# A change to a kernel

A Trainium2 kernel in raw Bass. Each change is traced through the code before it is run; then its result is given, and at the end why.

## The inputs

From the reference program:

~~~python
D_MODEL = 1024
BATCH = 1
SEQ = 1024
DEPTH = 1
BLOCK = 128
FOX_HEADS = 8
FOX_HD = 64
SWA_HEADS = 8
SWA_KV = 2
SWA_HD = 64
WINDOW = 128
POOL_WINDOWS = (2, 4, 8, 16)
POOL_GROUPS = 4
POOL_GW = 128
POOL_W = POOL_GROUPS * POOL_GW
CONV_W = 512
CONV_K = 31
N_BRANCH = 4
PEER_HEADS = 8
PEER_DQ = 256
N_KEYS = 128
N_EXPERTS = N_KEYS * N_KEYS
PEER_TOPK = 16
PEER_CHUNK = 128
LN_EPS = 1e-5
ALPHA = (2 * DEPTH) ** 0.25
BETA = (8 * DEPTH) ** -0.25
IN_SIZES = (FOX_HEADS * FOX_HD, FOX_HEADS * FOX_HD, FOX_HEADS * FOX_HD, FOX_HEADS,
            SWA_HEADS * SWA_HD, SWA_KV * SWA_HD, SWA_KV * SWA_HD,
            POOL_W, 2 * CONV_W, N_BRANCH * D_MODEL)
D_IN = 3 * FOX_HEADS * FOX_HD + FOX_HEADS + SWA_HEADS * SWA_HD + 2 * SWA_KV * SWA_HD + POOL_W + 2 * CONV_W + N_BRANCH * D_MODEL
kernel_name = "fox_pool_conv_swa_peer_deepnorm_hybrid"
_drawn_inputs = setup_inputs
def setup_inputs(seed: int = 0) -> dict:
    key = jax.random.key(seed)
    ks = jax.random.split(key, 32)
    n = lambda k, shape: jax.random.normal(k, shape, jnp.float32)
    L, D = DEPTH, D_MODEL
    return {
        "x": n(ks[0], (BATCH, SEQ, D)),
        "w_in": n(ks[1], (L, D, D_IN)) * D ** -0.5,
        "b_f": 3.0 + 0.5 * n(ks[2], (L, FOX_HEADS)),
        "swa_sinks": 0.5 * n(ks[3], (L, SWA_HEADS)),
        "pool_w": n(ks[4], (L, POOL_GROUPS, POOL_GW, POOL_GW)) * POOL_GW ** -0.5,
        "pool_scale": 1.0 + 0.1 * n(ks[5], (L, POOL_W)),
        "dw_w": n(ks[6], (L, CONV_K, CONV_W)) * CONV_K ** -0.5,
        "dw_b": 0.02 * n(ks[7], (L, CONV_W)),
        "conv_ln_g": 1.0 + 0.1 * n(ks[8], (L, CONV_W)),
        "conv_ln_b": 0.02 * n(ks[9], (L, CONV_W)),
        "p_fox": n(ks[10], (L, FOX_HEADS * FOX_HD, D)) * (FOX_HEADS * FOX_HD) ** -0.5 * BETA,
        "p_swa": n(ks[11], (L, SWA_HEADS * SWA_HD, D)) * (SWA_HEADS * SWA_HD) ** -0.5 * BETA,
        "p_pool": n(ks[12], (L, POOL_W, D)) * POOL_W ** -0.5 * BETA,
        "p_conv": n(ks[13], (L, CONV_W, D)) * CONV_W ** -0.5 * BETA,
        "w_out": n(ks[14], (L, D, D)) * D ** -0.5 * BETA,
        "ln1_g": 1.0 + 0.1 * n(ks[15], (L, D)),
        "ln1_b": 0.02 * n(ks[16], (L, D)),
        "peer_wq": n(ks[17], (L, D, PEER_HEADS * PEER_DQ)) * D ** -0.5,
        "peer_k1": n(ks[18], (L, N_KEYS, PEER_DQ // 2)) * (PEER_DQ // 2) ** -0.5,
        "peer_k2": n(ks[19], (L, N_KEYS, PEER_DQ // 2)) * (PEER_DQ // 2) ** -0.5,
        "peer_u": n(ks[20], (L, N_EXPERTS, D)) * D ** -0.5,
        "peer_v": n(ks[21], (L, N_EXPERTS, D)) * BETA,
        "ln2_g": 1.0 + 0.1 * n(ks[22], (L, D)),
        "ln2_b": 0.02 * n(ks[23], (L, D)),
    }
def setup_inputs(seed=0):
    import zlib
    import numpy as np
    out = dict(_drawn_inputs(seed))
    spreads = {}
    factors = {'swa_sinks': 3.414, 'dw_b': 3.362, 'conv_ln_b': 4.731, 'ln2_b': 2.923}
    for name, (base, spread) in spreads.items():
        noise = np.random.default_rng([zlib.crc32(name.encode()), seed]).standard_normal(out[name].shape)
        drawn = base * np.exp(spread * noise) if base else spread * noise
        out[name] = __import__('jax').numpy.asarray(drawn.astype(out[name].dtype))
    for name, factor in factors.items():
        out[name] = (out[name] * factor).astype(out[name].dtype)
    return out
~~~

## The kernel

This version passes the check below. Parts that the changes do not touch are left out, as marked.

~~~python
from contextlib import ExitStack
import concourse.bass as bass
from concourse import mybir
import numpy as np
ALU = mybir.AluOpType
ACT = mybir.ActivationFunctionType
AX = mybir.AxisListType
F32 = mybir.dt.float32
F16 = mybir.dt.float16
BF16 = mybir.dt.bfloat16
U32 = mybir.dt.uint32
P = 128
D = 1024
T = 1024
KD = D // P
NCH = T // P
H = 8
# ... lines 18 to 20 left out
TOPK = 16
NKEY = 128
NSEL = H * TOPK
NEXP = NKEY * NKEY
ND = NCH // 2
DT = ND * P
NU = 2
NV = 8
# ... lines 29 to 31 left out
ALPHA = 2.0 ** 0.25
WS = 256.0
# ... lines 34 to 52 left out
def project(nc, ctx, M, A):
    sem = lambda n: ctx.enter_context(nc.semaphore(n))
    Tt, xh, xl, hc, cacc, wf, wh, wl, pa, pb, sq, rs = (
        M[n] for n in "T xh xl hc cacc wf wh wl pa pb sq rs".split())
    ps = M["ps"]
    cv = M["chan"]
    yT_pool, yT_conv = M["yT_pool"], M["yT_conv"]
    w_in = [sem("w_in0"), sem("w_in1")]
# ... lines 61 to 69 left out
        sem(n) for n in "mean_mm centred squared sq_used conv_std normed silu".split())
# ... lines 71 to 81 left out
        for dst, src in M["const_loads"]:
# ... lines 83 to 89 left out
    def _(act):
        def split(b, s):
            act.wait_ge(w_in[s], b * 8 + (16 - 8 * s))
            act.activation(wh[s][:], wf[s][:], ACT.Copy, scale=WS)
            act.activation(wf[s][:], wf[s][:], ACT.Copy, scale=WS).then_inc(w_scaled, 1)
# ... lines 95 to 129 left out
        for b in range(24, B_ALL):
# ... lines 131 to 147 left out
            if b == 28:
# ... lines 149 to 152 left out
                for g in range(4):
                    act.wait_ge(silu, g + 1)
                    act.activation(yT_conv[:, g, :, 0, :], cacc[:, g, :].rearrange("p (a b) -> p a b", a=NCH),
                                   ACT.Copy).then_inc(conv_hi, 1)
# ... lines 157 to 173 left out
    def _(pe):
        def unit(s, half, by_token, first=False):
# ... lines 176 to 190 left out
        def block_of(b, s, by_token, first=False):
            pe.wait_ge(w_ready, b + 1)
            for half in range(2):
                if not first:
                    pe.wait_ge(evac, 2 * b + (half - 3))
                unit(s, half, by_token, first)
# ... lines 197 to 233 left out
        for half in range(2):
# ... lines 235 to 240 left out
    def _(dve):
# ... lines 242 to 249 left out
        for g in range(4):
            dve.wait_ge(sig, g + 1)
            nc.vector.tensor_tensor(hc[:, g, CK - 1:], Tt[:, S_CA + g, :], Tt[:, S_CG + g, :],
                                    ALU.mult).then_inc(h_done, 1)
        dve.wait_ge(h_done, 4)
        dve.wait_ge(c_in, 16 * len(M["const_loads"]))
        with dve.Fori(0, 2) as q:
            for k in range(CK):
                for r in range(2):
# ... lines 259 to 265 left out
                    else:
                        dve.wait_ge(tap, q * (2 * CK) + (2 * k + r - 1))
                        nc.vector.scalar_tensor_tensor(acc, src, w, acc, ALU.mult, ALU.add).then_inc(tap, 1)
        dve.wait_ge(evac, 2 * 12)
        n = 0
        for g in range(4):
# ... lines 272 to 274 left out
            for s in range(g + 1):
                src, dst = bufs[s % 2], bufs[(s + 1) % 2]
                dve.wait_ge(d_pool, n)
                nc.vector.tensor_tensor(dst[:, 16:], src[:, 16:], src[:, 16 - 2 ** s:16 + T - 2 ** s],
                                        ALU.add).then_inc(d_pool, 1)
# ... lines 280 to 282 left out
            nc.vector.tensor_tensor(M["p16"][:], R[:, 16:32], M["rc"][:, g, :], ALU.mult).then_inc(d_pool, 1)
# ... lines 284 to 298 left out
        for g in range(4):
            nc.vector.tensor_tensor(cacc[:, g, :], cacc[:, g, :], rs[:], ALU.mult).then_inc(normed, 1)
# ... lines 301 to 304 left out
        for g in range(4):
            dve.wait_ge(pool_hi, g + 1)
            nc.vector.scalar_tensor_tensor(
                yT_pool[:, g, :, 1, :], ps[:, 4 + 2 * (g % 2):6 + 2 * (g % 2), :].rearrange("p a (b c) -> p (a b) c", b=4),
                cv[:, 3, g:g + 1], yT_pool[:, g, :, 0, :], ALU.mult, ALU.subtract).then_inc(pool_lo, 1)
def attention(nc, ctx, M, A):
    sem = lambda n: ctx.enter_context(nc.semaphore(n))
    Tt, ps = M["T"], M["ps"]
# ... lines 313 to 338 left out
    f_abs, f_exp, f_ln, f_z, f_c = (sem(n) for n in "f_abs f_exp f_ln f_sig f_cum".split())
    cb_mm, cb_done = sem("decay_mm"), sem("decay_copied")
    s_done, s_read, p_done = sem("scores"), sem("scores_read"), sem("probs")
# ... lines 342 to 345 left out
    ws_done, ws_max, ws_exp, ws_den, ws_pv, ws_y = (
        sem(n) for n in "swa_scores swa_max swa_exp swa_den swa_pv swa_y".split())
# ... lines 348 to 351 left out
    def copied(ins, g):
        ins.then_inc(t_copied[g % 2], 1)
# ... lines 354 to 356 left out
    def _(act):
# ... lines 358 to 363 left out
        def copy_group(g):
            kind = groups[g][0]
            bank = ps[:, 4 + g % 2, :]
# ... lines 367 to 374 left out
            elif kind == "y":
                _, j, q = groups[g]
                act.activation(yT_fox[:, j, q, 0, :], bank[:, 0:P], ACT.Copy).then_inc(y_hi, 1)
# ... lines 378 to 384 left out
            else:
                _, n = groups[g]
                act.activation(yT_swa[:, :, n, 0, :], bank.rearrange("p (a b) -> p a b", a=4),
                               ACT.Copy).then_inc(y_hi, 1)
        for i in range(2 * H):
            act.wait_ge(cb_mm, i + 1)
            act.activation(cb[:, i // 2, 512 * (i % 2):512 * (i % 2) + 512], ps[:, 6 + i % 2, :],
                           ACT.Copy).then_inc(cb_done, 1)
        for u in range(NU + 3):
            if u < NU:
                W = (units[u][1] + 1) * P
                act.wait_ge(s_read, u + 1)
                act.activation(sb[u % 3][:, 0:W], sb[u % 3][:, 0:W], ACT.Exp, scale=-1.0,
                               bias=nb[:, u % 4:u % 4 + 1], accum_out=rsum[:, u % 4:u % 4 + 1]).then_inc(p_done, 1)
# ... lines 399 to 403 left out
        def swa_exps(n):
            k0 = P if n == 0 else 0
# ... lines 406 to 423 left out
    def _(pe):
        def scores(u):
# ... lines 426 to 439 left out
        def turn(g):
            group_free(pe, g)
            kind = groups[g][0]
            bank = ps[:, 4 + g % 2, :]
# ... lines 444 to 460 left out
        def values(u):
            j, q, r = units[u]
            for g in fox_groups[u]:
                pe.wait_ge(t_copied[g % 2], g // 2 + 1)
            if u >= 2:
                pe.wait_ge(y_done, u - 1)
            for b in range(q + 1):
                m = pe.matmul(ps[:, 6 + u % 2, 0:HD], pt[u % 2][:, b, :],
                              Tt[:, S_VF + j, b * P + r * HD:b * P + r * HD + HD], start=b == 0, stop=b == q)
            m.then_inc(pv, 1)
# ... lines 471 to 478 left out
        for u in range(NU + 2):
            if u + 1 < NU:
                scores(u + 1)
            if u < NU:
                pe.wait_ge(p_done, u + 1)
# ... lines 484 to 490 left out
        def swa_scores(n):
            k0 = P if n == 0 else 0
# ... lines 493 to 529 left out
    def _(dve):
# ... lines 531 to 540 left out
        nc.vector.tensor_tensor_scan(ft[:], M["ones_t"][:], fz[:], 0.0, ALU.mult, ALU.add).then_inc(f_z, 1)
        dve.wait_ge(f_z, 3)
        nc.vector.tensor_scalar(M["negc"][:], ft[:], -1.0 / SC, None, ALU.mult).then_inc(f_c, 1)
        def copy_group(g):
            kind = groups[g][0]
            bank = ps[:, 4 + g % 2, :]
# ... lines 547 to 554 left out
            elif kind == "y":
                _, j, q = groups[g]
                dve.wait_ge(y_hi, j * NCH + q + 1)
# ... lines 558 to 566 left out
            else:
                _, n = groups[g]
                dve.wait_ge(y_hi, 4 * NCH + n + 1)
                copied(nc.vector.tensor_tensor(yT_swa[:, :, n, 1, :], bank.rearrange("p (a b) -> p a b", a=4),
                                               yT_swa[:, :, n, 0, :], ALU.subtract), g)
        def finish(u):
            j, q, r = units[u]
            dve.wait_ge(p_done, u + 1)
# ... lines 575 to 578 left out
            nc.vector.tensor_scalar(Tt[:, S_QF + j, c:c + HD], ps[:, 6 + u % 2, 0:HD],
                                    rsum[:, u % 4:u % 4 + 1], None, ALU.mult).then_inc(y_done, 1)
        dve.wait_ge(cb_done, 2 * H)
        for u in range(NU + 3):
            if u < NU:
# ... lines 584 to 589 left out
                nc.vector.tensor_tensor_reduce(
                    sb[u % 3][:, 0:W], ps[:, b0:b0 + 2, :].rearrange("p a b -> p (a b)")[:, 0:W],
                    cb[:, 2 * j + r, 0:W], -SC, 3e38, ALU.add, ALU.min, nb[:, u % 4:u % 4 + 1]).then_inc(s_read, 1)
# ... lines 593 to 599 left out
        def swa_max(n):
            k0 = P if n == 0 else 0
# ... lines 602 to 609 left out
            nc.vector.tensor_scalar(M["wnb"][:], M["wnb"][:], -1.0, None, ALU.mult).then_inc(ws_max, 1)
        def swa_finish(n):
            dve.wait_ge(ws_pv, n + 1)
            for r in range(2):
                ins = nc.vector.tensor_tensor(
# ... lines 615 to 618 left out
            ins.then_inc(ws_y, 1)
# ... lines 620 to 638 left out
def merge(nc, ctx, M, A):
    sem = lambda n: ctx.enter_context(nc.semaphore(n))
    Tt, ps, xh, xl, sf, sh, sl, sg, tmp = (M[n] for n in "T ps xh xl sf sh sl sg tmp".split())
# ... lines 642 to 646 left out
    gate_mm, y_mm, gate, product = sem("gate_mm"), sem("y_mm"), sem("gate"), sem("product")
# ... lines 648 to 664 left out
    def _(act):
        def split(i, s):
            act.wait_ge(s_in[s], 8 * i + (16 - 8 * s))
            act.activation(sh[s][:], sf[s][:], ACT.Copy, scale=WS)
            act.activation(sf[s][:], sf[s][:], ACT.Copy, scale=WS).then_inc(scaled, 1)
# ... lines 670 to 715 left out
    def _(dve):
        nc.vector.memset(tmp[0][:], 0.0).then_inc(free, 4)
        for t in range(3):
            dve.wait_ge(first_high, t + 1)
            third = slice(4 * t, 4 * t + 4)
            ins = nc.vector.scalar_tensor_tensor(sl[0][:, third, :], sf[0][:, third, :], WS, sh[0][:, third, :],
                                                 ALU.mult, ALU.subtract)
        ins.then_inc(ready, 1)
        with dve.Fori(0, NQ) as cq:
            for b in range(NB):
                for c in range(NCH):
# ... lines 727 to 730 left out
                    if b == 0:
                        nc.vector.scalar_tensor_tensor(out, ps[:, 4 + c % 4, 0:CW], RWS, sg[c % 4][:],
                                                       ALU.mult, ALU.mult).then_inc(free, 1)
                    else:
                        nc.vector.scalar_tensor_tensor(tmp[c % 2][:], ps[:, 4 + c % 4, 0:CW], RWS, sg[c % 4][:],
                                                       ALU.mult, ALU.mult).then_inc(free, 1)
                        dve.wait_ge(free, i + 5)
                        nc.vector.tensor_tensor(out, out, tmp[c % 2][:], ALU.add)
SEQ = [("m", 0), ("m", 1), ("m", 2), ("x", 0), ("m", 3), ("x", 1), ("m", 4), ("x", 2), ("m", 5), ("x", 3),
       ("m", 6), ("x", 4), ("m", 7), ("x", 5), ("x", 6), ("x", 7)]
M_STEP = {c: i for i, (kind, c) in enumerate(SEQ) if kind == "m"}
X_STEP = {c: i for i, (kind, c) in enumerate(SEQ) if kind == "x"}
# ... lines 743 to 762 stand in the diff
    for n in range(NROW):
        if n == 64:
            last[5], last[6] = 48, 49
        s = min(last, key=lambda k: (last[k], k))
        prev.append(last[s])
        last[s] = n
        count[s] += 1
        slot.append(s)
# ... lines 771 to 834 stand in the diff
    Tt, ps, ident = M["T"], M["ps"], M["ident"]
# ... lines 836 to 844 stand in the diff
    sc = sco[:].rearrange("p (b n) -> p b n", n=NKEY)
    oh = sco[:].rearrange("p (e a) -> p e a", a=16)
    wo = Tt[:, S_WO:S_WO + 8, :].bitcast(F16).rearrange("p k (h c) -> p k h c", h=2)
    wof = [Tt[:, S_WOF + i, :] for i in range(2)]
    wqt = [Tt[:, 10 + i, :] for i in range(2)]
    xin = [Tt[:, 8 + i, :] for i in range(2)]
    x1t = Tt[:, 0:4, :].rearrange("p a (b t) -> p (a b) t", b=2)
    ut = [Tt[:, 4 + i, :].rearrange("p (k e) -> p k e", k=KD) for i in range(NUT)]
# ... lines 853 to 859 stand in the diff
    x1 = [Tt[:, S_X1 + c, :] for c in range(NCH)]
    kt, iota, cand, v16, ix, top, pos, posf = (
        M[n] for n in "kt iota cand v16 ix top pos posf".split())
    idx, gg, hid, pick, pt, gh16 = (M[n] for n in "idx_all gg_all hid_all pick pick_t gh16".split())
# ... lines 864 to 869 left out
    ln_in, keys_in = sem("ln_in"), sem("keys_in")
    wo_high, wo_ready = sem("wo_high"), sem("wo_ready")
    fold_mm, fold_hi, fold_lo = sem("fold_mm"), sem("fold_hi"), sem("fold_lo")
    turned, t_hi, t_lo, mix, summed, normed = (sem(n) for n in "turned t_hi t_lo mix_mm summed normed".split())
    s_mm, s_out, s_stored, x1_stored = (sem(n) for n in "s_mm s_out s_stored x1_stored".split())
    sc_in, sc_free, exp_in, exp_out = (sem(n) for n in "sc_in sc_free exp_in exp_out".split())
# ... lines 876 to 879 left out
    dense_mm, dense_out = sem("dense_turned"), sem("dense_x1t")
    u_in = [sem(f"u_in{i}") for i in range(NUT)]
    h_mm, h_out = sem("h_mm"), sem("h_out")
# ... lines 883 to 894 stand in the diff
        return x1[c]
    @block.sync
    def _(sp):
# ... lines 898 to 903 left out
        sp.dma_start(ln[:], A["ln"][:, 0:2]).then_inc(ln_in, 16)
        sp.dma_start(iota[:], A["iota"]).then_inc(ln_in, 16)
# ... lines 906 to 911 left out
        for i, (kind, c) in enumerate(SEQ):
            if kind == "m":
# ... lines 914 to 916 left out
                if c % 2:
                    sp.wait_ge(normed, c + 1)
                    sp.dma_start(A["x1"][c // 2], x1[c]).then_inc(x1_stored, 16)
            else:
                sp.wait_ge(s_out, 4 * c + 4)
                sp.dma_start(A["scores"][c], stage[:]).then_inc(s_stored, 16)
                if c == 0:
                    sp.wait_ge(s_stored, 16)
                    sp.dma_start(sco[:], A["scores"][0]).then_inc(sc_in, 16)
                elif c == 2:
                    sp.wait_ge(sc_free, 1)
                    sp.dma_start(sco[:], A["scores"][1]).then_inc(sc_in, 16)
        sp.wait_ge(x1_stored, 16 * ND)
        sp.wait_ge(s_stored, 16 * NCH)
        def choice_load(k):
            sp.wait_ge(sc_free, k)
            sp.dma_start(sco[:], A["scores"][CHOICES[k]]).then_inc(sc_in, 16)
        def weights_store(w):
            sp.wait_ge(w_out, 32 * w + 32)
            for a in range(4):
# ... lines 937 to 983 stand in the diff
            sp.dma_start(out[P * c:P * c + P, :], dense[d]).then_inc(stored, 16)
            if d < 2:
                sp.dma_start(again[d], A["x1"][d + 2]).then_inc(again_in, 16)
        sp.wait_ge(stored, 16 * ND)
        sp.wait_ge(sparse_stored, 16 * ND)
        sp.wait_ge(again_in, 16 * ND)
    @block.gpsimd
    def _(pool):
        def finished(g):
            c = 2 * g
            pool.wait_ge(sparse_done, g + 1)
            pool.dma_start(out[P * c:P * c + P, :], x1[c]).then_inc(sparse_stored, 16)
        for n in range(NROW):
            g, r = divmod(n, 2 * NSEL)
            if r == 0:
                pool.wait_ge(chosen, g + 1)
            if n % 4 == 0 and R_PREV[n + 3] >= 0:
                pool.wait_ge(used, max(R_PREV[n:n + 4]) + 1)
            e = r % NSEL
# ... lines 1003 to 1019 stand in the diff
        def turn(i):
            kind, c = SEQ[i]
            if i:
# ... lines 1023 to 1025 left out
            for k in range(KD):
                m = pe.transpose(ps[:, k // 4, P * (k % 4):P * (k % 4) + P], x1[c][:, P * k:P * k + P], ident[:])
# ... lines 1028 to 1069 left out
        for i, (kind, c) in enumerate(SEQ):
            if i + 1 < len(SEQ):
                turn(i + 1)
            (mixed if kind == "m" else scored)(i, c)
        for d in range(ND):
            if d >= 2:
                pe.wait_ge(dense_out, d - 1)
            for k in range(KD):
                m = pe.transpose(ps[:, 2 + 2 * (d % 2) + k // 4, P * (k % 4):P * (k % 4) + P],
                                 x1[2 * d + 1][:, P * k:P * k + P], ident[:])
            m.then_inc(dense_mm, 1)
        pe.wait_ge(dense_out, ND)
        pe.wait_ge(s_out, 4 * NCH)
        def table_block(u):
# ... lines 1084 to 1090 stand in the diff
        def turn_picks(w):
            pe.wait_ge(picked, w + 1)
            if w:
                pe.wait_ge(tri_out, w)
# ... lines 1095 to 1097 left out
        def weight_group(w, q):
            n = 32 * w + q
            pe.wait_ge(a_done, n + 1)
            if n >= 3:
                pe.wait_ge(w_out, n - 2)
            for t in range(4):
                dst = ps[:, 1 + n % 3, P * t:P * t + P]
# ... lines 1105 to 1111 stand in the diff
                if at <= u < at + 16:
                    for q in range(2 * (u - at), 2 * (u - at) + 2):
                        weight_group(w, q)
# ... lines 1115 to 1136 stand in the diff
            act.wait_ge(turned, i + 1)
            if i >= 2:
                kind, c = SEQ[i - 2]
                act.wait_ge(*((mix, c + 1) if kind == "m" else (s_mm, 4 * c + 4)))
            act.activation(hp[i % 2][0], ps[:, 0:2, :].rearrange("p a b -> p (a b)"), ACT.Copy).then_inc(t_hi, 1)
        def exps(k):
            act.wait_ge(exp_in, k + 1)
            act.activation(gx[:], gx[:], ACT.Exp).then_inc(exp_out, 1)
        high(0)
        for b in range(2 * H):
# ... lines 1147 to 1152 left out
            if b < KD:
                if b >= 2:
                    act.wait_ge(wo_in[b % 2], 16 * (b // 2))
                act.activation(wo[:, b, 0, :], wof[b % 2], ACT.Copy, scale=WS).then_inc(wo_high, 1)
# ... lines 1157 to 1175 left out
        def pick_copies(w):
# ... lines 1177 to 1180 left out
            act.activation(pt[:, 0:2, :].rearrange("p a b -> p (a b)"), ps[:, 0, 0:2 * P], ACT.Copy).then_inc(tri_hi, 1)
            act.activation(gh16[:], ps[:, 0, 2 * P:3 * P], ACT.Copy, scale=GS)
            act.activation(pt[:, 2, :], ps[:, 0, 2 * P:3 * P], ACT.Copy, scale=GS).then_inc(tri_hi, 1)
            act.wait_ge(tri_hi, 2 * w + 2)
            act.activation(pt[:, 3, :], gh16[:], ACT.Copy).then_inc(tri_out, 1)
            act.wait_ge(tri_lo, w + 1)
            act.wait_ge(tri_out, w + 1)
        def gated(w, q):
# ... lines 1189 to 1192 left out
            for t in range(4):
                tok = slice(4 * q + t, 4 * q + t + 1)
                act.activation(ah[:, n % 4, t, :], o1[:, n % 4, t, :], ACT.Copy, scale=pt[:, 3, tok])
                ins = act.activation(o1[:, n % 4, t, :], o1[:, n % 4, t, :], ACT.Copy, scale=pt[:, 2, tok])
            ins.then_inc(a_done, 1)
        def weights_out(w, q):
# ... lines 1199 to 1202 left out
            act.activation(wst[:, :, 4 * q:4 * q + 4], ps[:, 1 + n % 3, :].rearrange("p (t i) -> p i t", t=4),
                           ACT.Copy, scale=1.0 / GS).then_inc(w_out, 1)
        def hid_out(g):
            act.wait_ge(used, 2 * NSEL * g + NSEL)
            act.activation(hid[:, g % 2, :], hid[:, g % 2, :], ACT.Gelu).then_inc(hid_gelu, 1)
# ... lines 1208 to 1214 stand in the diff
                    for q in range(2):
                        gated(w, q)
                if at <= u < at + 16:
                    for q in range(2 * (u - at), 2 * (u - at) + 2):
                        weights_out(w, q)
                    for q in range(2 * (u - at) + 2, min(2 * (u - at) + 4, 32)):
                        gated(w, q)
            act.wait_ge(h_mm, u + 1)
            if u >= 4:
                act.wait_ge(h_st[u % 4], 16 * (u // 4))
            act.activation(hout[u % 4], ps[:, 4 + u % 4, :], ACT.Gelu).then_inc(h_out, 1)
# ... lines 1226 to 1262 stand in the diff
        def layer_norm(row):
            gain, shift = ln[:, 0, :], ln[:, 1, :]
            for i in range(2):
                nc.vector.bn_stats(st[:, i, :], row[:, 512 * i:512 * i + 512])
# ... lines 1267 to 1269 left out
            nc.vector.scalar_tensor_tensor(row, row, mv[:, 0:1], gain, ALU.subtract, ALU.mult)
            nc.vector.tensor_scalar(rs[:, 1:2], mv[:, 1:2], EPS, None, ALU.add)
            dve.drain()
            nc.vector.tensor_scalar(rs[:, 2:3].bitcast(U32), rs[:, 1:2].bitcast(U32), 1, None, ALU.logical_shift_right)
            nc.vector.tensor_scalar(rs[:, 1:2], rs[:, 1:2], -0.5, None, ALU.mult)
# ... lines 1275 to 1287 left out
        def first_norm(c):
# ... lines 1289 to 1292 left out
            nc.vector.scalar_tensor_tensor(x1[c], ps[:, 2 + 2 * (c % 2):4 + 2 * (c % 2), :].rearrange("p a b -> p (a b)"),
                                           RWS, xin[c % 2], ALU.mult, ALU.add).then_inc(summed, 1)
            dve.drain()
            layer_norm(x1[c]).then_inc(normed, 1)
        def choose(c, k):
# ... lines 1298 to 1390 left out
            elif k in (129, 132):
                s = (k - 129) // 3
                ins = nc.vector.tensor_reduce(keys_of[:, s, :], oh, AX.X, ALU.add)
                if s:
                    ins.then_inc(sc_free, 1)
# ... lines 1396 to 1411 left out
            elif k == 135:
                dst = pick[:, (c // 2) % 2, 2, :] if c % 2 else gg[:, (c // 2) % 2, :]
                nc.vector.tensor_tensor(dst.rearrange("p (h k) -> p h k", h=H), gx[:].rearrange("p (h k) -> p h k", h=H),
                                        gsum[:].rearrange("p (h o) -> p h o", o=1).to_broadcast([P, H, TOPK]),
                                        ALU.mult).then_inc(picked if c % 2 else chosen, 1)
                dve.drain()
        def onehots(w, q):
            n = 32 * w + q
            if n == 0:
                dve.wait_ge(s_stored, 16 * NCH)
                dve.wait_ge(x1_stored, 16 * ND)
                dve.wait_ge(dense_mm, ND)
            if q == 0:
                dve.wait_ge(tri_hi, 2 * w + 2)
                nc.vector.tensor_tensor(pt[:, 2, :], pt[:, 2, :], gh16[:], ALU.subtract).then_inc(tri_lo, 1)
            if n >= 4:
                dve.wait_ge(w_mm, n - 3)
            keys = iota[:].rearrange("p (o n) -> p o n", o=1).to_broadcast([P, 4, NKEY])
            for f, dst in ((1, o2), (0, o1)):
                ins = nc.vector.tensor_tensor(
                    dst[:, n % 4, :, :],
                    pt[:, f, 4 * q:4 * q + 4].rearrange("p (t o) -> p t o", o=1).to_broadcast([P, 4, NKEY]), keys,
# ... lines 1434 to 1473 stand in the diff
                dve.drain()
            src = ring[R_SLOT[n]]
            dve.wait_ge(landed[R_SLOT[n]], 16 * R_USE[n])
            if r < NSEL:
                nc.vector.tensor_tensor_reduce(src, src, x1[2 * g], 1.0, 0.0, ALU.mult, ALU.add,
                                               hid[:, g % 2, e:e + 1]).then_inc(used, 1)
            elif e < 2:
                nc.vector.tensor_scalar(acc[e], src, hid[:, g % 2, e:e + 1], None, ALU.mult).then_inc(used, 1)
            else:
                dve.wait_ge(used, n - 1)
                nc.vector.scalar_tensor_tensor(acc[e % 2], src, hid[:, g % 2, e:e + 1], acc[e % 2], ALU.mult, ALU.add
                                               ).then_inc(used, 1)
            if r == 2 * NSEL - 1:
                dve.drain()
                nc.vector.tensor_tensor(acc[0], acc[0], acc[1], ALU.add)
# ... lines 1489 to 1498 stand in the diff
            for a in range(2):
                u = 2 * b + a
                dve.wait_ge(fold_hi, u + 1)
                nc.vector.scalar_tensor_tensor(
                    mp[:, 1, 4 * a:4 * a + 4, P * b:P * b + P], ps[:, 4 + u % 4, :].rearrange("p (j n) -> p j n", j=4),
                    WS, mp[:, 0, 4 * a:4 * a + 4, P * b:P * b + P], ALU.mult, ALU.subtract).then_inc(fold_lo, 1)
            if b < KD:
                dve.wait_ge(wo_high, b + 1)
                nc.vector.scalar_tensor_tensor(wo[:, b, 1, :], wof[b % 2], WS, wo[:, b, 0, :], ALU.mult,
                                               ALU.subtract).then_inc(wo_ready, 1)
        for i, (kind, c) in enumerate(SEQ):
# ... lines 1510 to 1516 left out
            if i == X_STEP[2]:
                for k in range(70, NT):
                    choose(0, k)
            for n in range(*D_ROWS.get(i, (0, 0))):
                row(n)
# ... lines 1522 to 1537 stand in the diff
    keep = lambda n, s, d: ctx.enter_context(nc.sbuf_tensor(n, s, d))
    M = {}
    M["T"] = keep("tiles", [P, NSLOT, T], F32)
    M["ps"] = ctx.enter_context(nc.psum_tensor("ps", [P, 8, 512], F32))
# ... lines 1542 to 1544 left out
    def pair_view(ap):
        return ap.bitcast(F16).rearrange("p j (q h c) -> p j q h c", q=NCH, h=2)
    M["yT_fox"] = pair_view(Tt[:, S_QF:S_QF + 4, :])
# ... lines 1548 to 1554 stand in the diff
    with ExitStack() as early:
        sb = lambda n, s, d: early.enter_context(nc.sbuf_tensor(n, s, d))
        M["xh"], M["xl"] = sb("x_hi_t", [P, KD, T], F16), sb("x_lo_t", [P, KD, T], F16)
# ... lines 1558 to 1616 left out
        for n, name, shape, dt in (
                ("kt", "keys_t", [P, 2, NKEY], F32), ("iota", "iota_sb", [P, NKEY], F32),
                ("st", "bn_st", [P, 2, 6], F32), ("mv", "bn_mv", [P, 2], F32), ("rstd", "rstd", [P, 3], F32),
                ("idx_all", "expert_ids", [P, ND, NSEL], U32), ("gg_all", "gates", [P, 2, NSEL], F32),
                ("hid_all", "hidden_sums", [P, 2, NSEL], F32), ("pick", "picks", [P, 2, 3, NSEL], F32),
                ("pick_t", "picks_t", [P, 4, P], F32), ("gh16", "gate_hi", [P, P], F16),
# ... lines 1623 to 1633 left out
def layout(x, w_in, b_f, swa_sinks, pool_w, pool_scale, dw_w, dw_b, conv_ln_g, conv_ln_b,
# ... lines 1635 to 1640 left out
    at = dict(zip(names, zip(np.cumsum([0] + sizes[:-1]), sizes)))
# ... lines 1642 to 1644 left out
    wt = np.concatenate([cols[n] for n in "ca cg po qs qf kf ks vf vs".split()], 1)
# ... lines 1646 to 1649 left out
    def rows(v):
# ... lines 1651 to 1693 left out
    A = {n: nc.dram_tensor(n, a.shape, mybir.dt.from_np(a.dtype), kind="ExternalInput").ap()
         for n, a in arrays.items()}
# ... lines 1696 to 1700 left out
~~~

## The check

Each version is built for the chip and then run in the instruction-level simulator with its race detector on. The run must end, and the outputs must be finite and agree with the reference within bounds. A version can fail by a data race, a semaphore race, a deadlock, NaN or inf, wrong values, a read of memory that it has not written, or a refusal by the build. The simulator fills memory that was never written with NaN and refuses most reads of bytes that still belong to an earlier tile. The race detector takes semaphore waits and drains, with what follows from them, as order. Queue order serves between TensorE's matmuls and transposes, except in the row-tile case below; on another engine it does not order a compute instruction's write after an earlier compute instruction's read, whatever the distance. It also counts as data races, when nothing orders them, two engines on one PSUM bank and 32-partition quadrant, reads included; two matmuls from different row tiles of one tiling mode into one bank and quadrant; and two Pool instructions in which different Q7 cores both read or both write the same 16 partitions, the cores being counted from each operand's start partition. A wait on an engine's compute instruction covers its earlier compute instructions. Most reads of SBUF or PSUM bytes last written under another tensor's name are refused, padding included.

## Change 1, to the kernel above

~~~diff
--- before.py
+++ after.py
@@ -743,20 +743,11 @@
 GS = 4096.0
 ROOT_GUESS = float(0x5F3759DF)
 NROW = 2 * ND * NSEL
-CHOICES = [0, 1, 3, 5, 2, 7, 4, 6]
+CHOICES = [0, 1, 3, 2, 5, 7, 4, 6]
 NT = 136
-WINDOW_AT = [4, 24, 44, 64]
-NPRE = 80
-GB = 8
-NG = NEXP // P // GB
-COMPUTED = [3, 5, 7, 9, 11, 13]
-NPR, NVT, NHT, NUT = 20, 8, 4, 4
-ROW_FUSED = 322
-def block_order():
-    early = iter(range(NPRE))
-    late = iter(range(NPRE, NEXP // P))
-    return [next(late if j // GB in COMPUTED else early) for j in range(NEXP // P)]
-BLOCK = block_order()
+WINDOW_AT = [8, 38, 68, 98]
+NBLK = NEXP // P
+NV, NUT = 6, 4
 def ring_tables():
     last = {s: -1 for s in range(5)}
     slot, use, prev, count = [], [], [], {s: 0 for s in range(7)}
@@ -771,64 +762,42 @@
         use.append(count[s])
     return slot, use, prev
 R_SLOT, R_USE, R_PREV = ring_tables()
-def pass_rows():
-    cost = [41.0 if 1 <= h <= 24 else 27.4 for h in range(2 * NG)]
-    total = sum(cost[:31])
-    rows, at = [], 0.0
-    for h in range(2 * NG + 1):
-        rows.append(int(ROW_FUSED + (NROW - 2 - ROW_FUSED) * min(at / total, 1.0)))
-        at += cost[min(h, 31)]
-    return rows
-PASS_ROW = pass_rows()
-def product_rows():
-    done = 12
-    at = {}
-    for j in range(done):
-        at.setdefault(ROW_FUSED + 2 + 2 * j, []).append(j)
-    for h in range(2 * NG):
-        s, hf = divmod(h, 2)
-        nxt = s + 1 in COMPUTED
-        upto = min(GB * (s + 1) + 6 if nxt and not hf else GB * (s + 2) + (2 if not hf else 4), NEXP // P)
-        a, b = PASS_ROW[h], PASS_ROW[h + 1]
-        new = list(range(done, upto))
-        for i, j in enumerate(new):
-            at.setdefault(max(a + 6 + (b - a - 4) * i // max(len(new), 1), ROW_FUSED + 2 + 2 * j), []).append(j)
-        done = max(done, upto)
-    return at
-PRODUCT_AT = product_rows()
-PRODUCT_ROW = {j: n for n, js in PRODUCT_AT.items() for j in js}
-SUM_AT = {min(PASS_ROW[h + 1] + 5, NROW + h): h for h in range(2 * NG - 1)}
-def prefix_loads(j):
-    return sum(1 for i in range(NHT, j + 1) if i % NHT == j % NHT and BLOCK[i] < NPRE)
-H_LOAD_AT = {}
-for _j in range(NHT, NEXP // P):
-    if BLOCK[_j] < NPRE:
-        H_LOAD_AT.setdefault(min(PRODUCT_ROW[_j - NHT] + 8, NROW - 1), []).append(_j)
-GELU_HID = {g: next(h for h in range(2 * NG) if PASS_ROW[h + 1] > 256 * g + 128 or h == 2 * NG - 1)
-            for g in range(1, ND)}
-FOUR = {320: 4, 520: 6}
-EXP_LATE = {c: next(h for h in range(2 * NG) if PASS_ROW[h + 1] > n + 62) for n, c in FOUR.items()}
-def spread(first, rows, lead=0):
-    n = NT - lead
-    return {first + i: (lead + n * i // rows, lead + n * (i + 1) // rows) for i in range(rows)}
+CHOICE_BLOCKS = {3: (2, 30), 2: (30, 52), 5: (52, 66), 7: (70, 96), 4: (98, 124)}
+def block_rows():
+    rows, at = [], 42.0
+    for u in range(NBLK):
+        rows.append(int(at))
+        pairs = any(w - 1 <= u < w + 15 for w in WINDOW_AT)
+        left = 8.8 if any(w <= u < w + 16 for w in WINDOW_AT) else 7.1
+        left -= 2.8 if pairs else 0.0
+        left -= sum(0.36 * NT / (b - a) for a, b in CHOICE_BLOCKS.values() if a <= u < b)
+        at += max(left, 1.0) / 1.31
+    return rows + [int(at)]
+BLOCK_ROW = block_rows()
+ROW_VALUES = BLOCK_ROW[NBLK]
+def block_of(n):
+    return max(u for u in range(NBLK) if BLOCK_ROW[u] <= n)
+PRODUCT_AT = {}
+for _j in range(NBLK):
+    PRODUCT_AT.setdefault(ROW_VALUES + 2 + (NROW - 26 - ROW_VALUES) * _j // NBLK, []).append(_j)
 def choice_rows():
-    at = {}
-    def put(c, table):
-        for n, (a, b) in table.items():
-            at.setdefault(n, []).append((c, a, b))
-    put(1, spread(3, 38))
-    put(3, spread(44, 38))
-    put(5, spread(114, 38))
-    put(2, spread(184, 24))
-    put(7, spread(210, 36))
-    put(4, spread(320, 62))
-    put(6, spread(520, 62))
-    return at
-CHOICE_AT = choice_rows()
+    at, turn = {}, {}
+    spans = {c: (BLOCK_ROW[a], BLOCK_ROW[b]) for c, (a, b) in CHOICE_BLOCKS.items()}
+    spans[1], spans[6] = (3, 41), (524, 590)
+    for c, (a, b) in spans.items():
+        for i in range(b - a):
+            k0, k1 = NT * i // (b - a), NT * (i + 1) // (b - a)
+            at.setdefault(a + i, []).append((c, k0, k1))
+            if k0 <= 123 < k1:
+                turn[c] = a + i
+    return at, turn
+CHOICE_AT, EXP_ROW = choice_rows()
+EXP_AT = {c: block_of(n) for c, n in EXP_ROW.items() if 42 <= n < ROW_VALUES}
+HID_AT = {g: block_of(2 * NSEL * g + NSEL - 1) for g in range(ND) if 2 * NSEL * g + NSEL <= ROW_VALUES}
 ONEHOT_AT = {}
-for _w, _n in enumerate((42, 112, 182, 252)):
-    for _q in range(32):
-        ONEHOT_AT.setdefault(_n + 2 * _q, []).append((_w, _q))
+for _w, _u in enumerate(WINDOW_AT):
+    for _i in range(16):
+        ONEHOT_AT[BLOCK_ROW[_u - 1 + _i]] = [(_w, 2 * _i), (_w, 2 * _i + 1)]
 D_ROWS = {X_STEP[3]: (0, 8), X_STEP[4]: (8, 16), X_STEP[5]: (16, 24), X_STEP[6]: (24, 32), X_STEP[7]: (32, 40)}
 def ffn(nc, ctx, M, A, out):
     sem = lambda n: ctx.enter_context(nc.semaphore(n))
@@ -836,9 +805,9 @@
     big, hl, ln, stage, sco = (M[n] for n in "big hl ln stage sco".split())
     mp = big[:].bitcast(F16).rearrange("p (h k n) -> p h k n", h=2, k=KD)
     wst = big[:].rearrange("p (i t) -> p i t", t=P)
-    pr = [big[:, DT * j:DT * j + DT] for j in range(NPR)]
-    vt = [big[:, DT * (NPR + j):DT * (NPR + j) + DT] for j in range(NVT)]
-    ht = [big[:, DT * (NPR + NVT + j):DT * (NPR + NVT + j) + DT] for j in range(NHT)]
+    vt = [big[:, D * j:D * j + D] for j in range(NV)]
+    gt, ht, wt = ([big[:, D * NV + DT * (j + o):D * NV + DT * (j + o) + DT] for j in range(k)]
+                  for o, k in ((0, NV), (NV, NV), (2 * NV, 4)))
     hp = [[hl[:, a, b, :] for b in range(2)] for a in range(2)]
     acc = [hl[:, a, :, :].rearrange("p b c -> p (b c)").bitcast(F32) for a in range(2)]
     hout = [ln[:, i // 2, DT * (i % 2):DT * (i % 2) + DT] for i in range(4)]
@@ -853,7 +822,6 @@
     o2 = Tt[:, 17, :].bitcast(F16).rearrange("p (s t n) -> p s t n", s=4, t=4)
     ah = Tt[:, 19, :].bitcast(F16).rearrange("p (s t n) -> p s t n", s=4, t=4)
     o1 = stage[:, 1024:2048].bitcast(F16).rearrange("p (s t n) -> p s t n", s=4, t=4)
-    half_sum = [stage[:, DT * t:DT * t + DT] for t in range(4)]
     dense = [Tt[:, 13 + 2 * d, :] for d in range(ND)]
     again = [sco[:, 0:D], sco[:, D:2 * D]]
     ring = [Tt[:, i, :] for i in (10, 11, 20, 21)] + [M["extra"][:]] + xin
@@ -883,12 +851,9 @@
     h_st = [sem(f"h_stored{i}") for i in range(4)]
     tri_mm, tri_hi, tri_out, tri_lo = (sem(n) for n in "tri_mm tri_hi tri_out tri_lo".split())
     o_done, a_done, w_mm, w_out, w_st = (sem(n) for n in "onehots gated w_mm w_out w_stored".split())
-    w_in = [sem(f"w_in{i}") for i in range(NPR // 4)]
-    v_in = [sem(f"v_in{i}") for i in range(NVT // 2)]
-    h_in = [sem(f"h_in{i}") for i in range(NHT)]
-    h_first = sem("h_first")
+    v_in = [sem(f"v_in{i}") for i in range(NV)]
     sc_late, sparse_stored = sem("sc_late"), sem("sparse_stored")
-    p_done, v_mm, v_out, added = (sem(n) for n in "products v_mm v_out added".split())
+    p_done, v_used = sem("products"), sem("v_used")
     sparse_done, dense_done, again_in, stored = (sem(n) for n in "sparse_done dense_done again_in stored".split())
     block = ctx.enter_context(nc.Block())
     def t_src(c):
@@ -937,47 +902,32 @@
                 sp.dma_start(A["weights"][32 * a:32 * a + 32, :, P * w:P * w + P].rearrange("b e t -> e b t"),
                              wst[:, 32 * a:32 * a + 32, :]).then_inc(w_st, 16)
         choice_load(2)
+        weights_store(0)
         choice_load(3)
-        weights_store(0)
         choice_load(4)
         weights_store(1)
         choice_load(5)
         weights_store(2)
         choice_load(6)
         weights_store(3)
-        def weights_load(j):
-            if j < NEXP // P:
-                sp.dma_start(pr[j % NPR], A["weights"][BLOCK[j]]).then_inc(w_in[j // 4 % (NPR // 4)], 16)
-        def value_load(h, i):
-            if h < 2 * NG:
-                s, hf = divmod(h, 2)
-                sp.dma_start(vt[i], A["v_blocks"][BLOCK[GB * s + i], :, DT * hf:DT * hf + DT]).then_inc(v_in[i // 2], 16)
+        def value_block(j):
+            s = j % NV
+            sp.dma_start(vt[s], A["v_blocks"][j]).then_inc(v_in[s], 16)
+            sp.wait_ge(h_st[j % 4], 16 * (j // 4 + 1))
+            sp.dma_start(ht[s], A["h"][j]).then_inc(v_in[s], 16)
+            sp.dma_start(gt[s], A["weights"][j]).then_inc(v_in[s], 16)
         sp.wait_ge(w_st, 64 * ND)
-        for j in range(4):
-            weights_load(j)
-            b = BLOCK[j]
-            sp.wait_ge(h_st[b % 4], 16 * (b // 4 + 1))
-            sp.dma_start(ht[j], A["h"][b]).then_inc(h_first, 16)
-            value_load(0, j)
-        for j in range(4, GB):
-            weights_load(j)
-            value_load(0, j)
-        for j in range(GB, NPR):
-            weights_load(j)
+        for j in range(NV):
+            value_block(j)
         for i in range(4):
-            sp.wait_ge(h_st[i], 16 * (NPRE // 4))
+            sp.wait_ge(h_st[i], 16 * (NBLK // 4))
         sp.dma_start(ln[:], A["ln"][:, 2:4]).then_inc(ln_in, 16)
-        for h in range(2 * NG):
-            s, hf = divmod(h, 2)
-            for i in range(GB):
-                sp.wait_ge(v_mm, GB * h + i + 1)
-                value_load(h + 1, i)
-                if hf:
-                    weights_load(GB * s + i + NPR)
-            if h == 26:
-                sp.wait_ge(sc_free, NCH)
-                for d in range(2):
-                    sp.dma_start(again[d], A["x1"][d]).then_inc(again_in, 16)
+        for j in range(NV, NBLK):
+            sp.wait_ge(v_used, j - NV + 1)
+            value_block(j)
+        sp.wait_ge(sc_free, NCH)
+        for d in range(2):
+            sp.dma_start(again[d], A["x1"][d]).then_inc(again_in, 16)
         for d in range(ND):
             sp.wait_ge(dense_done, d + 1)
             c = 2 * d + 1
@@ -1003,17 +953,13 @@
             nc.gpsimd.indirect_dma_start(
                 ring[R_SLOT[n]], None, A["u" if r < NSEL else "v"],
                 bass.IndirectOffsetOnAxis(ap=idx[:, g, e:e + 1], axis=0)).then_inc(landed[R_SLOT[n]], 16)
-            if n == 400:
+            if n == 510:
                 pool.wait_ge(sc_free, 7)
                 pool.dma_start(sco[:], A["scores"][CHOICES[7]]).then_inc(sc_late, 16)
             if r == 140 and g > 1:
                 finished(g - 1)
-            if n == 2 * NSEL + NSEL + 20:
+            if n == 610:
                 finished(0)
-            for j in H_LOAD_AT.get(n, ()):
-                b = BLOCK[j]
-                pool.wait_ge(p_done, j - NHT + 1)
-                pool.dma_start(ht[j % NHT], A["h"][b]).then_inc(h_in[j % NHT], 16)
         finished(ND - 1)
     @block.tensor
     def _(pe):
@@ -1084,7 +1030,7 @@
             pe.wait_ge(u_in[u % NUT], 16 * (u // NUT + 1))
             if u >= 4:
                 pe.wait_ge(h_out, u - 3)
-            bank = (4 if u < NPRE else 0) + u % 4
+            bank = 4 + u % 4
             for k in range(KD):
                 m = pe.matmul(ps[:, bank, :], ut[u % NUT][:, k, :], x1t[:, k, :], start=k == 0, stop=k == KD - 1)
             m.then_inc(h_mm, 1)
@@ -1105,7 +1051,7 @@
                 pe.matmul(dst, o2[:, n % 4, t, :], ah[:, n % 4, t, :], start=True, stop=False)
                 m = pe.matmul(dst, o2[:, n % 4, t, :], o1[:, n % 4, t, :], start=False, stop=True)
             m.then_inc(w_mm, 1)
-        for u in range(NPRE):
+        for u in range(NBLK):
             for w, at in enumerate(WINDOW_AT):
                 if u == at - 1:
                     turn_picks(w)
@@ -1115,22 +1061,15 @@
             table_block(u)
         pe.wait_ge(w_out, 32 * ND)
         pe.wait_ge(tri_out, ND)
-        pe.wait_ge(h_out, NPRE)
-        for h in range(2 * NG):
-            s, hf = divmod(h, 2)
-            if h:
-                pe.wait_ge(v_out, 4 * h)
-            for i in range(GB):
-                j = GB * s + i
-                pe.wait_ge(v_in[i // 2], 32 * h + 32)
-                pe.wait_ge(p_done, j + 1)
-                for t in range(ND):
-                    m = pe.matmul(ps[:, 4 + t, :], pr[j % NPR][:, P * t:P * t + P], vt[i], start=i == 0,
-                                  stop=i == GB - 1)
-                m.then_inc(v_mm, 1)
-            if 1 <= h <= 24:
-                for u in range(NPRE + 2 * h - 2, NPRE + 2 * h):
-                    table_block(u)
+        pe.wait_ge(h_out, NBLK)
+        for j in range(NBLK):
+            pe.wait_ge(v_in[j % NV], 48 * (j // NV + 1))
+            pe.wait_ge(p_done, j + 1)
+            for t in range(ND):
+                for half in range(2):
+                    m = pe.matmul(ps[:, 2 * t + half, :], wt[j % 4][:, P * t:P * t + P],
+                                  vt[j % NV][:, DT * half:DT * half + DT], start=j == 0, stop=j == NBLK - 1)
+            m.then_inc(v_used, 1)
     @block.scalar
     def _(act):
         def high(i):
@@ -1208,7 +1147,7 @@
         def next_table(u):
             if u + NUT < NEXP // P:
                 act.dma_start(ut[u % NUT], A["u_t"][u + NUT]).then_inc(u_in[u % NUT], 16)
-        for u in range(NPRE):
+        for u in range(NBLK):
             for w, at in enumerate(WINDOW_AT):
                 if u == at - 1:
                     pick_copies(w)
@@ -1226,37 +1165,17 @@
             next_table(u)
             act.wait_ge(h_out, u + 1)
             act.dma_start(A["h"][u], hout[u % 4]).then_inc(h_st[u % 4], 16)
-            if u == 2:
+            if u == 1:
                 exps(1)
-            if u == 12:
-                exps(2)
-            if u == 26:
-                hid_out(0)
-            if u == 31:
-                exps(3)
-            if u == 48:
-                exps(4)
-            if u == 57:
-                exps(5)
-        for h in range(2 * NG):
-            for c, at in EXP_LATE.items():
-                if at == h:
+            for c, at in EXP_AT.items():
+                if at == u:
                     exps(CHOICES.index(c))
-            for g, at in GELU_HID.items():
-                if at == h:
+            for g, at in HID_AT.items():
+                if at == u:
                     hid_out(g)
-            act.wait_ge(v_mm, GB * h + GB)
-            if h:
-                act.wait_ge(added, h)
-            for t in range(ND):
-                act.activation(half_sum[t], ps[:, 4 + t, :], ACT.Copy).then_inc(v_out, 1)
-            if 1 <= h <= 24:
-                for u in range(NPRE + 2 * h - 2, NPRE + 2 * h):
-                    j = GB * COMPUTED[(u - NPRE) // GB] + (u - NPRE) % GB
-                    act.wait_ge(h_mm, u + 1)
-                    act.wait_ge(p_done, j - NHT + 1)
-                    act.activation(ht[j % NHT], ps[:, u % 4, :], ACT.Gelu).then_inc(h_out, 1)
-                    next_table(u)
+        exps(7)
+        for g in range(len(HID_AT), ND):
+            hid_out(g)
     @block.vector
     def _(dve):
         st, mv, rs = M["st"], M["mv"], M["rstd"]
@@ -1434,40 +1353,24 @@
                     ALU.is_equal)
             ins.then_inc(o_done, 1)
         def product(j):
-            dve.wait_ge(w_in[j // 4 % (NPR // 4)], 64 * (j // NPR + 1))
-            if j < NHT:
-                dve.wait_ge(h_first, 16 * NHT)
-            elif BLOCK[j] < NPRE:
-                dve.wait_ge(h_in[j % NHT], 16 * prefix_loads(j))
-            else:
-                dve.wait_ge(h_out, BLOCK[j] + 1)
-            nc.vector.tensor_tensor(pr[j % NPR], pr[j % NPR], ht[j % NHT], ALU.mult).then_inc(p_done, 1)
-        def add_half(h):
-            s, hf = divmod(h, 2)
-            for t in range(ND):
-                dst = dense[t][:, DT * hf:DT * hf + DT]
-                dve.wait_ge(v_out, 4 * h + t + 1)
-                if s == 0:
-                    ins = nc.vector.tensor_copy(dst, half_sum[t])
-                else:
-                    ins = nc.vector.tensor_tensor(dst, dst, half_sum[t], ALU.add)
-            ins.then_inc(added, 1)
+            s = j % NV
+            dve.wait_ge(v_in[s], 48 * (j // NV + 1))
+            if j >= 4:
+                dve.wait_ge(v_used, j - 3)
+            nc.vector.tensor_tensor(wt[j % 4], gt[s], ht[s], ALU.mult).then_inc(p_done, 1)
         def second_norm(g):
-            if g == 0:
-                dve.wait_ge(ln_in, 48)
+            dve.wait_ge(ln_in, 48)
             layer_norm(x1[2 * g]).then_inc(sparse_done, 1)
         def row(n):
             g, r = divmod(n, 2 * NSEL)
             e = r % NSEL
+            for w, q in ONEHOT_AT.get(n, ()):
+                onehots(w, q)
             for c, a, b in CHOICE_AT.get(n, ()):
                 for k in range(a, b):
                     choose(c, k)
-            for w, q in ONEHOT_AT.get(n, ()):
-                onehots(w, q)
             for j in PRODUCT_AT.get(n, ()):
                 product(j)
-            if n in SUM_AT:
-                add_half(SUM_AT[n])
             if r == NSEL:
                 dve.wait_ge(hid_gelu, g + 1)
                 nc.vector.tensor_tensor(hid[:, g % 2, :], hid[:, g % 2, :], gg[:, g % 2, :], ALU.mult)
@@ -1489,10 +1392,10 @@
                 dve.drain()
                 nc.vector.scalar_tensor_tensor(x1[2 * g], x1[2 * g], ALPHA, acc[0], ALU.mult, ALU.add)
                 dve.drain()
-                if g:
+                if g >= 2:
                     second_norm(g)
-            if n == 3 * NSEL:
-                second_norm(0)
+            if n in (592, 600):
+                second_norm((n - 592) // 8)
         low(0)
         dve.wait_ge(ln_in, 32)
         for b in range(2 * H):
@@ -1522,16 +1425,11 @@
         dve.wait_ge(s_mm, 4 * NCH)
         for n in range(D_ROWS[X_STEP[7]][1], NROW):
             row(n)
-        for n in sorted(k for k in PRODUCT_AT if k >= NROW):
-            for j in PRODUCT_AT[n]:
-                product(j)
-        for n in sorted(k for k in SUM_AT if k >= NROW):
-            add_half(SUM_AT[n])
-        add_half(2 * NG - 1)
-        dve.drain()
+        dve.wait_ge(v_used, NBLK)
         for d in range(ND):
             dve.wait_ge(again_in, 16 * (2 if d < 2 else 4))
-            nc.vector.scalar_tensor_tensor(dense[d], again[d % 2], ALPHA, dense[d], ALU.mult, ALU.add)
+            nc.vector.scalar_tensor_tensor(dense[d], again[d % 2], ALPHA,
+                                           ps[:, 2 * d:2 * d + 2, :].rearrange("p a b -> p (a b)"), ALU.mult, ALU.add)
             dve.drain()
             layer_norm(dense[d]).then_inc(dense_done, 1)
 def build_mix(nc, ctx, A, out):
@@ -1548,7 +1446,7 @@
     M["yT_pool"] = pair_view(Tt[:, S_PO:S_PO + 4, :])
     M["yT_swa"] = pair_view(Tt[:, S_QS:S_QS + 4, :])
     A = dict(A)
-    for n, shape in (("weights", (NEXP // P, P, DT)), ("h", (NPRE, P, DT)), ("scores", (NCH, P, 2 * H * NKEY)),
+    for n, shape in (("weights", (NEXP // P, P, DT)), ("h", (NBLK, P, DT)), ("scores", (NCH, P, 2 * H * NKEY)),
                      ("x1", (ND, P, D))):
         A[n] = nc.dram_tensor(n + "_kept", shape, F32, kind="Internal").ap()
     A["v_blocks"] = A["v"].rearrange("(b e) c -> b e c", e=P)
~~~

### Trace

**Step 1. Hunks in order.**
- Constants: CHOICES reordered; WINDOW_AT is 8/38/68/98; all 128 blocks go through DRAM `h`; NV becomes 6, NUT stays 4.
- Tables: `block_rows`, `PRODUCT_AT`, `choice_rows`, `EXP_AT`, `HID_AT`, `ONEHOT_AT` replace the pass tables.
- `big` is cut into vt, gt, ht, wt; `half_sum` goes.
- Semaphores: `v_in[6]` and `v_used` replace w_in, h_in, h_first, v_mm, v_out, added.
- SP: store 0 moves ahead of load 3; `value_block` is new; `again` is loaded after the blocks.
- Pool: the sco load moves to n=510, `finished(0)` to n=610; the ht loads go.
- PE: 128 table blocks on banks 4-7, then values accumulate in all 8 banks.
- ACT: exps and gelus are placed by table; the PSUM copies go.
- DVE: new product; onehots before choices; norms at 592 and 600; the tail reads PSUM.
- DRAM `h` has 128 blocks.

**Step 2. Space in `big`.** wst needs 128*128 = 16384 floats. vt takes 6*1024 = 6144, gt and ht take 3072 each, and wt takes 2048 from offset 12288. The end is 14336, inside the tensor. The views do not overlap one another.

**Step 3. Row numbers.** `left` sums to 128*7.1 + 64*1.7 - 64*2.8 - 5*48.96 = 593.6. Over 1.31 that is 453.1, so ROW_VALUES = 495. The smallest `left` is block 37: 7.1-2.8-2.23 = 2.07, or 1.58 rows. No two blocks share a row, so the plain assignment `ONEHOT_AT[BLOCK_ROW[...]] =` loses nothing. Selected values are B[2]=52, B[30]=153, B[52]=221, B[66]=260, B[70]=278, B[96]=372, B[98]=381, B[99]=384.

**Step 4. Can ACT and DVE block each other over `hid_out`?** Row 128 waits `hid_gelu`, and ACT runs `hid_out(0)` in block_of(127), about block 23. An exps call in that same block for a row after 128 would come first and deadlock. Chunk 3 spans 101 rows, so k=123 falls at i=92, row 144, about block 27. That is later. For g=1, block_of(383) is 98. Chunk 7 reaches k=123 at row 278+85 = 363, before it, and chunk 4 is far after it. HID_AT holds g=0 and 1 only (640 > 495). The tail runs `exps(7)` (row near 583), then gelus 2 and 3 (used 640 and 896), in DVE's order.

**Step 5. Onehots against the gate pipeline.** At B[v], DVE makes quads 2i and 2i+1 with i = v-at+1, waiting `w_mm` up to group 2i-3, which PE issues in block v-1. ACT in block v gates quads 2(v-at)+2 and +3, exactly the pair made at B[v]. If an exps row equals B[v], onehots come first in `row`, so ACT can reach its exps. At row 384 (block 99's row) the onehots need groups 0 and 1 of window 3 from PE block 98, gated in ACT block 97. `hid_out(1)` at the end of ACT block 98 needs only rows up to 383. No cycle there.

**Step 6. Picks before windows.** Chunk 1 ends at row 40, window 0 turns at block 7. Chunk 3 ends before B[30], window 1 turns at 37. Chunk 5 ends before B[66], window 2 at 67. Chunk 7 ends before B[96], window 3 at 97. Buffers `(c//2)%2` alternate 0,1,0,1. DVE has seen `tri_hi` of the older window before reusing one. gg[0] is rewritten by chunk 4 after row 128 read it, gg[1] by chunk 6 after row 384.

**Step 7. SP's queue.** Order is load 2, store 0 (w_out 32, block 23), load 3 (`sc_free` 3, near B[30]), load 4 (chunk 2 done), store 1 (block 53), load 5 for chunk 7 at block 70, store 2 (block 83), load 6 for chunk 4 at block 98, store 3 (block 113). Every load precedes its need, and no store waits on a later choice. `exps(k)` calls use indices 1, 2, 3, 4, 5, 6, 7 in order. How `choose` counts `sc_in` is left out.

**Step 8. Pool.** n=256 waits `chosen` 2, chunk 2 ending before row 221. n=510 waits `sc_free` 7, chunk 4 ending before row 495. n=512 needs `chosen` 3, also met. Chunk 6 uses rows 524 to 589. n=610 waits for the norm at row 592, n=652 for row 600, n=908 for row 767. DVE needs no later gather to reach any of these.

**Step 9. Value pipeline.** For j=0, SP waits `w_st` 256 before touching `big`, then issues three DMAs on `v_in[0]`. The only waits are for 48, the full sum, so partial increments cannot satisfy one. `h_st` is waited per block, and ACT does not issue store u+4 before its own wait on store u. j=6 waits `v_used` 1. PE's block 0 came after `v_in` 48 and `p_done` 1, so gt, ht and vt are finished with, and both waits for 48 precede the next increments. wt slot 0 is reused at j=4 after `v_used` 1. The last block, j=127, uses v slot 1, count 48*22, and wt slot 3, after `v_used` 124. DVE's first write to wt, over old wst bytes, follows `v_in`, hence `w_st`.

**Step 10. Progress of products.** Product 0 is at row 497, product 4 at 512, the last at 996. Product 6 needs SP past all `h_st` and PE past `h_out` 128. Blocks need only DVE rows below 495. Closed, and the final `again` load follows `sc_free` 8 from row 589 or before.

**Step 11. PSUM.** PE waits `w_out` 128, `tri_out` 4, `h_out` 128 before bank 0 to 7 writes, so ACT's reads are over. Each of 2t+half has one accumulation group over a whole 512-column bank, `start` at j=0, `stop` at j=127. As the Trainium skill's PSUM page puts it, a first_mm clears bits only within its own bank, so the eight open groups do not disturb each other. The tail waits `v_used` 128, then reads two banks as its sole PSUM input.

**Step 12. Tail data.** dense slots 17 and 19 were o2 and ah; PE's reads of them precede its value matmuls in completion, covered by `v_used`. dense slots 13 and 15 were covered by `dense_mm` and `x1_stored` waits in onehots. `layer_norm` there starts after a drain. At rows 592 and 600 it starts on statistics drained inside; x1[0] and x1[2] were drained at rows 255 and 511. `ln_in` 48 follows `h_st`, so hout is no longer read.

**Step 13. Names.** Module NV changes from 8 to 6 globally; any use in left-out lines of early phases is not visible. No printed line uses the old NV. Printed uses of the removed names are gone too.

**Step 14. Weighing.** The riskiest new access is DVE writing `wt` over wst bytes and under PE's reads. `dve.wait_ge(v_in[s], ...)` and `dve.wait_ge(v_used, j - 3)` close it. The schedule tables show no cycle. The remaining doubt lies in unseen choice lines and NV. The forecast is a pass.

Verdict before the run: it passes the check (chance of passing: 83 in 100).

### Result

The version passed the check. It also gave the right result on a Trainium2 chip.

## Why change 1 passed

A near version failed with a data race:

~~~text
RaceCondition: Single-core race (core 0)
READ(ln_sb) without proper synchronization with prior op WRITE(ln_sb) that updates ln_in to 48, but this READ only waited on ln_in >= 32. The prior op is SDMA packets on HWDGE queue of SP (qSPDynamicHW) engines 0,1,2,3,4,5,6,7,8,9,10,11,12,13,14,15 (#151 on engine 0).
Prior Instruction I-8382 :  SP DMACopy wait:S[h_stored3]>=512 out=[dt.float32@ln_sb_set:[[2048, 128], [1, 2048]]] in=[dt.float32@ln_set+2048:[[4096, 128], [1, 2048]]] queue=qSPDynamicHW mode=Copy oob_is_err=True cce_op=AluOpType.bypass single_packet=False ant_dge_precooked=True  update:S[ln_in]+=16
[cut]
~~~

From that version to this one:

~~~diff
--- before.py
+++ after.py
@@ -1360,6 +1360,5 @@
             nc.vector.tensor_tensor(wt[j % 4], gt[s], ht[s], ALU.mult).then_inc(p_done, 1)
         def second_norm(g):
-            if g == 0:
-                dve.wait_ge(ln_in, 48)
+            dve.wait_ge(ln_in, 48)
             layer_norm(x1[2 * g]).then_inc(sparse_done, 1)
         def row(n):
@@ -1394,8 +1393,8 @@
                 nc.vector.scalar_tensor_tensor(x1[2 * g], x1[2 * g], ALPHA, acc[0], ALU.mult, ALU.add)
                 dve.drain()
-                if g:
+                if g >= 2:
                     second_norm(g)
-            if n == 590:
-                second_norm(0)
+            if n in (592, 600):
+                second_norm((n - 592) // 8)
         low(0)
         dve.wait_ge(ln_in, 32)
~~~

`ln` holds the first norm's gain and shift, then serves as `hout`, and is refilled by SP with `A["ln"][:, 2:4]` only after all `h_st` waits. `layer_norm` reads it, so each second norm needs `ln_in` at 48.

In the near version that wait stood under `if g == 0`. There `if g:` called `second_norm(1)` at row 511, before `second_norm(0)` at row 590. The first second norm on the Vector queue therefore had only the opening `dve.wait_ge(ln_in, 32)`. The message says this: READ(ln_sb) waited on `ln_in >= 32`, while I-8382, issued after `h_stored3>=512` (16 * 32), raises it to 48. It does not name the reading instruction; likely it is the first `ln` read of `second_norm(1)`.

Now `dve.wait_ge(ln_in, 48)` runs in every `second_norm`. The calls come at rows 592, 600, 767 and 1023, for g = 0, 1, 2, 3, so the first already orders the rest and the tail's `layer_norm(dense[d])`. SP reaches the load once the 128 table blocks are stored; these need only rows below 495, so no cycle arises. That only full increments prove a DMA landed is the DMA skill page's rule; that the read must wait for it is the message's.

The trace in hindsight. The forecast was right. Step 12 touched the deciding place, but only as "`ln_in` 48 follows h_st, so hout is no longer read". It did not ask which `second_norm` runs first or whether each waits, the very point on which the near version broke. Step 4's "row near 583" is approximate and holds: chunk 6 passes k=123 at i=60, row 584. The row table of step 3, the pick and window order of steps 4 to 6, and the value pipeline of steps 9 and 10 recount correctly. Step 7 left the `sc_in` counts, and step 13 the old `NV` uses, to left-out lines; the pass settles both for the simulator, and the stated chip run gave right values.

To carry over. When a semaphore wait sits under an index condition and calls are moved, list the calls in queue order and check that the first reader of the reloaded buffer carries the wait.
